# A change to a kernel

A Trainium2 kernel in Tile. Each change is traced through the code before it is run; then its result is given, and at the end why.

## The inputs

From the reference program:

~~~python
D_MODEL = 1024
BATCH = 1
SEQ = 1024
DEPTH = 1
DEC_BATCH = 1
DEC_SEQ = 1024
PAST_LEN = 128
GRID_W = 64
GLA_HEADS = 4
GLA_DK = 64
GLA_DV = 128
GLA_KEY = GLA_HEADS * GLA_DK
GLA_VAL = GLA_HEADS * GLA_DV
GLA_RANK = 16
GLA_TAU = 16.0
GLA_CHUNK = 64
POOL_GROUPS = 4
POOL_GC = 64
POOL_WIDTH = POOL_GROUPS * POOL_GC
POOL_WINDOWS = (2, 4, 8, 16)
NA_HEADS = 4
NA_HD = 64
NA_WIDTH = NA_HEADS * NA_HD
NA_WIN_R = 8
NA_WIN_C = 16
N_BRANCH = 3
D_FF = -(-8 * D_MODEL // (3 * 256)) * 256
DEEPNORM_ALPHA = (2 * DEPTH) ** 0.25
DEEPNORM_BETA = (8 * DEPTH) ** -0.25
LN_EPS = 1e-5
RMS_EPS = 1e-6
IN_SIZES = (GLA_KEY, GLA_KEY, GLA_VAL, GLA_VAL, 2 * GLA_RANK, POOL_WIDTH, 3 * NA_WIDTH, N_BRANCH * D_MODEL)
D_IN = sum(IN_SIZES)
IN_OFFSETS = [int(v) for v in np.cumsum(IN_SIZES)[:-1]]
kernel_name = 'hybrid_gla_pool_natten_encoder'
_first_inputs = setup_inputs
_narrow_inputs = setup_inputs
~~~

The reference program's inputs, by name, type and shape:

~~~text
x_prompt: float32 [1, 1024, 1024]
x_sample: float32 [1, 1024, 1024]
w_in: float32 [1, 1024, 5664]
gla_up_f: float32 [1, 16, 256]
gla_up_b: float32 [1, 16, 256]
gla_bias_f: float32 [1, 256]
gla_bias_b: float32 [1, 256]
gla_norm: float32 [1, 128]
pool_w: float32 [1, 4, 64, 64]
pool_scale: float32 [1, 256]
na_rpb: float32 [1, 4, 15, 31]
w_br_a: float32 [1, 512, 1024]
w_br_b: float32 [1, 256, 1024]
w_br_c: float32 [1, 256, 1024]
w_out: float32 [1, 1024, 1024]
ln1_g: float32 [1, 1024]
ln1_b: float32 [1, 1024]
w_gate: float32 [1, 1024, 2816]
w_up: float32 [1, 1024, 2816]
w_down: float32 [1, 2816, 1024]
ln2_g: float32 [1, 1024]
ln2_b: float32 [1, 1024]
~~~

## The kernel

This version passes the check below. Parts that the changes do not touch are left out, as marked.

~~~python
from collections import deque
import numpy as np
import concourse.bass as bass
import concourse.tile as tile
from concourse import mybir
F32 = mybir.dt.float32
F32R = mybir.dt.float32r
U32 = mybir.dt.uint32
AF = mybir.ActivationFunctionType
ALU = mybir.AluOpType
PSUM = bass.MemoryType.PSUM
DRAM = bass.MemoryType.DRAM
T = 1024
D = 1024
NK = 8
DFF = 2816
NF = DFF // 128
ALPHA = 2.0 ** 0.25
LN_EPS = 1e-5
# ... lines 20 to 29 stand in the diff
class Side:
    def __init__(self):
        self.q = deque()
        self.credit = 0.0
        self.rate = 0.0
    def attach(self, steps, over_us):
        self.q.extend(steps)
        self.rate = len(self.q) / max(over_us, 1e-6)
        self.credit = 0.0
    def tick(self, us):
        self.credit += us * self.rate
        while self.credit >= 1.0 and self.q:
            self.credit -= 1.0
            self.q.popleft()()
    def drain(self):
        while self.q:
            self.q.popleft()()
# ... lines 47 to 57 stand in the diff
    def bank(self, tag="m"):
# ... lines 59 to 106 stand in the diff
            j = 0
            c0 = c0 % 512
        else:
            i, j = k // u["per"], k % u["per"]
        return u["hi"][i][:, j, c0:c0 + n], u["lo"][i][:, j, c0:c0 + n]
    def chunk(self, us, fn, units=(), ahead=AHEAD):
        self.chunks.append(dict(us=us, fn=fn, units=list(units), ahead=ahead))
    def hook(self, fn):
        self.chunk(0.0, fn)
    def run(self):
        order = []
        t = 0.0
        seen = set()
        for c in self.chunks:
            c["t"] = t
# ... lines 122 to 131 stand in the diff
            c["fn"]()
# ... lines 133 to 145 stand in the diff
    def const_gla(self):
        nc, ins, ct, q = self.nc, self.ins, self.ct, self.nc.sync
        self.up = ct([128, 4, 128], "up", F32R)
        raw = self.page("upr")
        raw3 = raw.rearrange("p (h c) -> p h c", h=4)
        nc.vector.memset(raw, 0.0)
        self.zb = ct([128, 4], "zb")
        for i, n in enumerate("fb"):
            for r in range(3):
                q.dma_start(out=raw3[64 * i + 16 * r:64 * i + 16 * r + 16, :, 64 * i:64 * i + 64],
                            in_=ins["gla_up_" + n][0].rearrange("r (h d) -> r h d", h=4))
# ... lines 157 to 164 left out
        def fin():
            nc.scalar.copy(self.up, raw3)
            for p in (32, 96):
                sl = slice(p, p + 32)
                nc.vector.tensor_tensor(out=self.up[sl], in0=raw3[sl], in1=self.up[sl], op=ALU.subtract)
        return [fin]
    def const_gla2(self):
        nc, ins, ct, q = self.nc, self.ins, self.ct, self.nc.sync
# ... lines 173 to 183 left out
    def const_misc(self):
        nc, ins, ct, q = self.nc, self.ins, self.ct, self.nc.sync
# ... lines 186 to 203 left out
        nc, ins, ct, q = self.nc, self.ins, self.ct, self.nc.gpsimd
# ... lines 205 to 233 left out
            def f():
                b = self.bank("s")
                g = self.G[pr][hf][:, j0:j0 + 7, :]
                nc.tensor.matmul(b[:, 0:280], mt[:, 128:256], g.rearrange("p j c -> p (j c)"), start=True, stop=True)
                nc.vector.tensor_copy(g, b[:, 0:280].rearrange("p (j c) -> p j c", j=7))
                bc = lambda x: x.rearrange("p (o c) -> p o c", o=1).to_broadcast([128, 7, 40])
                nc.vector.copy_predicated(g, bc(outm[:, 40 * hf:40 * hf + 40]), bc(mt[:, 0:40]))
            return f
        return [mask] + [fin(pr, hf, j0) for pr in range(2) for hf in range(2) for j0 in (0, 7)]
    def xload(self, s, half, st, hs=(0, 1)):
# ... lines 244 to 264 left out
    def w_cols(self, name, c0, n, k0=0, nk=NK):
        return self.ins[name][0, k0 * 128:(k0 + nk) * 128, c0:c0 + n].rearrange("(k p) c -> p k c", p=128)
    def fm_product(self, b, u, xT, th, last=True):
        for k in range(NK):
            p = xT[k][th]
            self.mm3(b, self.w(u, k, 0, 128), (p.hi, p.lo), k == 0, k == NK - 1)
            if k == 3 or (last and k == 7):
                self.side.tick(12 * MM512)
    def fm_unit(self, S, c0, evac):
        u = self.unit(self.w_cols("w_in", c0, 128), [128, NK, 128])
        for th in range(2):
            def f(th=th):
                b = self.bank("m")
                self.fm_product(b, u, S.xT, th, False)
                evac(b, th)
                self.side.tick(12 * MM512)
            self.chunk(24 * MM512, f, [u])
    def tm_block(self, S, c0, evac):
        us = [self.unit(self.w_cols("w_in", c0, 256, 4 * i, 4), [128, 4, 256]) for i in range(2)]
        def part(tp):
# ... lines 285 to 295 left out
        for tp in range(4):
            self.chunk(24 * MM512, part(tp), us)
    def cv_lr(self, S):
        nc = self.nc
        S.lrT = [None, None]
        S.cv = self.dram.tile([T, 256], F32, tag="cv", name="cv")
        banks = {}
        ks = ((0, 3), (3, 3), (6, 2))
        for hf in range(2):
            if hf:
# ... lines 306 to 314 stand in the diff
                            if i == 0:
                                banks[t] = self.bank("m")
                            for kk in range(n):
                                k = k0 + kk
                                self.mm3(banks[t][:, 0:288], self.xt(S, k, t), self.w(u, kk, 0, 288), k == 0, k == NK - 1)
                            if i == 2:
                                self.cv_evac(S, banks.pop(t), t)
                        self.side.tick(2 * n * 3 * 0.123)
                    self.chunk(2 * n * 3 * 0.123, f, [u], 2.5)
    def cv_evac(self, S, b, t):
# ... lines 325 to 330 left out
        src = b[:, 256:288].rearrange("p (d r) -> p d r", d=2)
# ... lines 332 to 340 left out
        if t % 4 == 3:
            lrp = S.lrp
            def step():
                b2 = self.bank("s")
                for i in range(4):
                    sl = slice(i * 128, i * 128 + 128)
# ... lines 347 to 358 left out
        st = {}
# ... lines 360 to 441 left out
        def f(b, tp):
            p = self.page("v")
            self.nc.scalar.copy(p, b)
            S.v[pr].append(p)
# ... lines 446 to 448 left out
        def f(b, tp):
            t = self.page("ogt")
            nc.scalar.activation(t, b, AF.Tanh, scale=0.5)
            nc.vector.scalar_tensor_tensor(out=t, in0=t, scalar=1.0, in1=b, op0=ALU.add, op1=ALU.mult)
            t4 = t.rearrange("p (i c) -> p i c", c=128)
            g = self.gn.rearrange("p (o c) -> p o c", o=1).to_broadcast([128, 4, 128])
            nc.gpsimd.tensor_tensor(out=t4, in0=t4, in1=g, op=ALU.mult)
            S.og[pr].append(t)
# ... lines 457 to 460 left out
        st = {}
# ... lines 462 to 465 left out
            def f():
                b = self.bank("s")
                for j in range(4 * b_, 4 * b_ + 4):
                    nc.tensor.transpose(b[:, (j % 4) * 128:(j % 4) * 128 + 128], blk(S.k[h], j), self.ident)
                p = self.page("kt")
                nc.scalar.copy(p, b)
                st.setdefault("kt", []).append(p)
# ... lines 473 to 554 left out
        S.ya = [[None, None] for _ in range(4)]
        steps = []
# ... lines 557 to 586 left out
        steps = []
        S.yb = [[None, None] for _ in range(2)]
# ... lines 589 to 632 left out
        def f(b, th):
            p = self.page("cq")
            self.nc.scalar.activation(p, b, AF.Copy, scale=-0.125)
            S.cq[pr].append(p)
        return f
    def ck_evac(self, S, pr):
        def f(b, th):
            hi, lo = self.page("ckh", F32R), self.page("ckl", F32R)
            self.split_psum(b, hi, lo)
            S.ck[pr].append(Pair(hi, lo))
# ... lines 643 to 645 left out
        S.cvh = []
# ... lines 647 to 653 left out
        st = {}
        S.yc[pr] = [None, None]
# ... lines 656 to 754 left out
            def f():
                if g < 16:
                    score(g)
                    if g + 2 < 16:
                        prep(g + 2)
                if 0 <= g - 2 < 16:
                    transp(g - 2)
                if 0 <= g - 3 < 16:
                    pv(g - 3)
            return f
        return load, [lambda: (prep(0), prep(1))] + [step(g) for g in range(19)]
    def gate_branch(self, S, br, wname, nk, get_y, first, last):
        nc = self.nc
        per = 512 // (nk * 128)
        ub = None
        for f_ in range(NK):
            if f_ % per == 0:
                ub = self.unit(self.w_cols(wname, f_ * 128, 128 * per, 0, nk), [128, nk, 128 * per])
            ug = self.unit(self.w_cols("w_in", O_GATE + br * D + f_ * 128, 128), [128, NK, 128])
            for th in range(2):
                def f(f_=f_, th=th, ub=ub, ug=ug):
# ... lines 776 to 781 left out
                    ys = get_y()
# ... lines 783 to 792 left out
                    if last:
                        hi, lo = self.page("mh", F32R), self.page("ml", F32R)
                        nc.scalar.activation(hi, m, AF.Copy, scale=0.5)
                        nc.vector.scalar_tensor_tensor(out=lo, in0=m, scalar=0.5, in1=hi, op0=ALU.mult, op1=ALU.subtract)
                        S.m[f_][th] = Pair(hi, lo)
                        if f_ == NK - 1:
                            for k in range(NK):
                                S.xT[k][th] = None
                    if f_ == NK - 1 and th == 1:
                        ys.clear()
                self.chunk((24 + 3 * nk) * MM512, f, [ub, ug])
# ... lines 804 to 853 stand in the diff
            pgs = []
            for h in range(2):
                p = self.page("lnb")
                self.nc.gpsimd.dma_start(out=p, in_=self.ins[name + v][0:1, h * 512:(h + 1) * 512].to_broadcast([128, 512]))
                pgs.append(p)
            S.ln.append(pgs)
# ... lines 860 to 866 stand in the diff
        mv = self.tiny([128, 3], "mv")
        nc.vector.bn_aggr(out=mv[:, 0:2], in_=S.bst.pop(t))
        nc.gpsimd.tensor_scalar(out=mv[:, 2:3], in0=mv[:, 1:2], scalar1=LN_EPS, scalar2=None, op0=ALU.add)
        nc.gpsimd.tensor_tensor(out=mv[:, 2:3], in0=mv[:, 2:3], in1=self.mhalf[:, 0:1], op=ALU.pow)
        S.mv[t] = mv
    def ln_norm(self, pgs, mv):
        for p in pgs:
            self.nc.vector.tensor_scalar(out=p, in0=p, scalar1=mv[:, 0:1], scalar2=mv[:, 2:3], op0=ALU.subtract, op1=ALU.mult)
    def ln1_step(self, S, t, ts):
        if t in ts:
            for h in range(2):
# ... lines 878 to 884 stand in the diff
            src = S.acc[4 * th + i][k // 4][:, (k % 4) * 128:(k % 4) * 128 + 128]
# ... lines 886 to 979 stand in the diff
            self.nc.vector.scalar_tensor_tensor(out=p, in0=p, scalar=S.mv[t][:, 0:1], in1=S.ln[0][h],
                                                op0=ALU.subtract, op1=ALU.mult)
    def ln2_norm(self, S, t, last):
        nc, mv = self.nc, S.mv[t]
        nc.vector.scalar_tensor_tensor(out=mv[:, 0:1], in0=mv[:, 0:1], scalar=-1.0, in1=mv[:, 2:3], op0=ALU.mult, op1=ALU.mult)
        for p in S.acc[t][1 if last else 0:]:
            nc.scalar.activation(p, p, AF.Identity, scale=mv[:, 2:3], bias=mv[:, 0:1])
    def ln2_out(self, S, s, t, last):
        nc = self.nc
        mv = S.mv.pop(t)
# ... lines 990 to 998 left out
        S.acc[t] = None
    def build(self):
        side, n = self.side, len(self.xs)
        Ss = [State() for _ in range(n)]
        for s, S in enumerate(Ss):
            self.sequence(Ss, s)
        self.run()
        side.drain()
    def start(self, S):
        nc = self.nc
        self.ident = self.ct([128, 128], "ident")
# ... lines 1010 to 1020 stand in the diff
        self.advance(0.5)
        for f in first[3:]:
            f()
        gate = self.tiny([128, 1], "gate", 1)
        nc.gpsimd.tensor_copy(gate, st[7, 1][:, 0:1])
        self.early = self.const_gla()
        self.more = self.const_na() + self.const_gla2()
        self.side.attach(self.xt_steps(S, 1, st), 11.0)
    def sequence(self, Ss, s):
        S, n, side, hook = Ss[s], len(self.xs), self.side, self.hook
        first, last = s == 0, s == n - 1
# ... lines 1032 to 1035 left out
        def after_cv():
            side.drain()
            steps = [f for z in zip(self.z_steps(S, 0), self.z_steps(S, 1)) for f in z]
            steps = [lambda: None] * 2 + steps
            if first:
                steps = self.early + steps + self.more
# ... lines 1042 to 1049 left out
        def na0():
            side.drain()
# ... lines 1052 to 1058 left out
        def na1():
            side.drain()
# ... lines 1061 to 1076 left out
        def g0():
            side.drain()
            side.attach(gla(0) + self.pool_steps(S) + [f for z in zip(self.z_steps(S, 2), self.z_steps(S, 3)) for f in z], 100.0)
        hook(g0)
        self.gate_branch(S, 2, "w_br_c", 2, lambda: S.yc, True, False)
        hook(side.drain)
# ... lines 1083 to 1085 left out
        self.tm_block(S, O_OG + 256, self.og_evac(S, 1))
        hook(lambda: side.attach(gla(1) + self.gla_y_steps(S), 98.0))
        self.gate_branch(S, 1, "w_br_b", 2, lambda: S.yb, False, False)
        hook(side.drain)
# ... lines 1090 to 1095 stand in the diff
            if not last:
                self.xload(s + 1, 0, st)
# ... lines 1098 to 1131 stand in the diff
        self.lr_steps = []
        self.c2, self.eq, self.ek = {}, {}, {}
        self.q = [[] for _ in range(4)]
        self.k = [[] for _ in range(4)]
        self.v = [[], []]
        self.og = [[], []]
        self.ya_tok = [[] for _ in range(4)]
        self.pseg = [None, None]
        self.cq = [[], []]
        self.ck = [[], []]
        self.yc = [None, None]
        self.m = [[None, None] for _ in range(NK)]
# ... lines 1144 to 1153 stand in the diff
    w2 = np.ones((128, 128), np.float32) + ident
    lt = (i[:, None] < i[None, :]).astype(np.float32)
    rev = -((i[:, None] // 32 == i[None, :] // 32) & (i[:, None] % 32 + i[None, :] % 32 == 31)).astype(np.float32)
    kc = np.arange(40)[None, :]
    outside = np.zeros((128, 80), np.float32)
    for hf in range(2):
        c0 = np.clip(32 * hf + i % 32 - 8, 0, 48)[:, None] - 24 * hf
        outside[:, 40 * hf:40 * hf + 40] = (kc < c0) | (kc >= c0 + 16)
    rc = np.zeros((128, 2, 16), np.float32)
    for g, w in enumerate((2, 4, 8, 16)):
        t = np.concatenate([np.arange(8), np.arange(T - 8, T)])
# ... lines 1165 to 1170 left out
def kernel(**inputs):
# ... lines 1172 to 1182 left out
    ys = [nc.dram_tensor(f"out_{i}", (1, T, D), _mybir.dt.float32, kind="ExternalOutput").ap() for i in range(2)]
# ... lines 1184 to 1187 left out
~~~

## The check

Each version is built for the chip and then run in the instruction-level simulator with its race detector on. The run must end, and the outputs must be finite and agree with the reference within bounds. A version can fail by a data race, a semaphore race, a deadlock, NaN or inf, wrong values, a read of memory that it has not written, or a refusal by the build. The simulator fills memory that was never written with NaN and refuses most reads of bytes that still belong to an earlier tile. Tile gives a tile its slot at its first write; tiles of one tag take their slots in the order in which the code first writes them, while other ready work may be reordered; a deadlock over slots is found when the kernel is built. The race detector takes semaphore waits and drains, with what follows from them, as order. Queue order serves between TensorE's matmuls and transposes, except in the row-tile case below; on another engine it does not order a compute instruction's write after an earlier compute instruction's read, whatever the distance. It also counts as data races, when nothing orders them, two engines on one PSUM bank and 32-partition quadrant, reads included; two matmuls from different row tiles of one tiling mode into one bank and quadrant; and two Pool instructions in which different Q7 cores both read or both write the same 16 partitions, the cores being counted from each operand's start partition. A wait on an engine's compute instruction covers its earlier compute instructions. Most reads of SBUF or PSUM bytes last written under another tensor's name are refused, padding included.

## Change 1, to the kernel above

~~~diff
--- before.py
+++ after.py
@@ -20,10 +20,12 @@
 RMS_EPS = 1e-6
 O_Q, O_K, O_V, O_OG, O_LR, O_PIN, O_CQ, O_CK, O_CV, O_GATE = 0, 256, 512, 1024, 1536, 1568, 1824, 2080, 2336, 2592
 BIG = 1e30
-MM512 = 0.216
-NPAGES = 88
-NRAW = 3
+MM512 = 0.227
+NPAGES = 94
+NRAW = 7
+NP = NF // 2
 AHEAD = 0.5
+PREP = 7.0
 class Pair:
     def __init__(self, hi, lo):
         self.hi, self.lo = hi, lo
@@ -47,11 +49,14 @@
 class Kernel:
     def __init__(self, tc, ins, xs, ys, pools):
         self.tc, self.nc, self.ins, self.xs, self.ys = tc, tc.nc, ins, xs, ys
-        self.const, self.pgp, self.rawp, self.small, self.ps, self.dram = pools
+        self.const, self.pgp, self.small, self.ps, self.dram = pools
         self.side = Side()
         self.order = []
+        self.raws = []
         self.n_dma = 0
+        self.n_prep = 0
         self.n_split = 0
+        self.n_done = 0
         self.chunks = []
     def page(self, name, dt=F32):
         return self.pgp.tile([128, 512], dt, tag="pg", name=name)
@@ -59,48 +64,80 @@
         return self.ps.tile([128, 512], F32, tag=tag, name="ps_" + tag)
     def tiny(self, shape, name, bufs=4):
         return self.small.tile(shape, F32, tag=name, name=name, bufs=bufs)
-    def mm3(self, out, a, b, start, stop):
+    def mm3(self, out, a, b, start, stop, **kw):
         mm = self.nc.tensor.matmul
-        mm(out, a[0], b[0], start=start, stop=False)
-        mm(out, a[0], b[1], start=False, stop=False)
-        mm(out, a[1], b[0], start=False, stop=stop)
+        mm(out, a[0], b[0], start=start, stop=False, **kw)
+        mm(out, a[0], b[1], start=False, stop=False, **kw)
+        mm(out, a[1], b[0], start=False, stop=stop, **kw)
     def split_psum(self, ps, hi, lo):
         self.nc.scalar.copy(hi, ps)
         self.nc.vector.tensor_tensor(out=lo, in0=ps, in1=hi, op=ALU.subtract)
     def unit(self, src, shape):
-        u = dict(src=src, shape=shape)
-        return u
-    def dma_unit(self, u):
-        _, a, b = u["shape"]
-        raw = self.rawp.tile([128, a, b], F32, tag="raw", name="raw")
-        if u.get("multi"):
-            for src, c0, n in u["src"]:
-                self.nc.sync.dma_start(out=raw[:, :, c0:c0 + n], in_=src)
-        else:
-            self.nc.sync.dma_start(out=raw, in_=u["src"])
-        u["raw"] = raw
-    def split_unit(self, u):
-        nc = self.nc
-        _, a, b = u["shape"]
+        _, a, b = shape
         per = max(1, 512 // b)
-        raw = u.pop("raw")
-        his, los = [], []
-        a0 = 0
-        while a0 < a:
+        raws = []
+        for a0 in range(0, a, per):
             n = min(per, a - a0)
             for b0 in range(0, b, 512):
                 w = min(512, b - b0)
-                hi = self.page("wh", F32R)
-                lo = self.page("wl", F32R)
-                hv = hi[:, 0:n * w].rearrange("p (a b) -> p a b", a=n)
-                lv = lo[:, 0:n * w].rearrange("p (a b) -> p a b", a=n)
-                rv = raw[:, a0:a0 + n, b0:b0 + w]
-                nc.scalar.copy(hv, rv)
-                nc.vector.tensor_tensor(out=lv, in0=rv, in1=hv, op=ALU.subtract)
-                his.append(hv)
-                los.append(lv)
-            a0 += n
-        u["hi"], u["lo"], u["per"], u["nb"] = his, los, per, (b + 511) // 512
+                if isinstance(src, list):
+                    part = [(x[:, a0:a0 + n, :], c0, c) for x, c0, c in src]
+                else:
+                    part = [(src[:, a0:a0 + n, b0:b0 + w], 0, w)]
+                raws.append(dict(src=part, n=n, w=w))
+        return dict(raws=raws, per=per, nb=(b + 511) // 512)
+    def quartet_units(self, src):
+        blocks = {}
+        for k, j in ((1, 1), (2, 1), (1, 2), (2, 2)):
+            ap = src(k, j)
+            n, w = ap.shape[1], ap.shape[2]
+            blocks[k, j] = dict(src=[(ap, 0, w)], n=n, w=w)
+        q = dict(blocks=blocks, tmp={})
+        use = {1: ((1, 1),), 2: ((2, 1),), 6: ((1, 1), (1, 2), (2, 2)), 5: (), 7: ((1, 2), (2, 2)), 4: ((2, 1),), 3: ((2, 2),)}
+        return {i: dict(raws=[blocks[x] for x in use[i]], q=q, i=i) for i in use}
+    def dma_raw(self, r):
+        raw = self.page("raw")[:, 0:r["n"] * r["w"]].rearrange("p (a b) -> p a b", a=r["n"])
+        for src, c0, n in r["src"]:
+            self.nc.sync.dma_start(out=raw[:, :, c0:c0 + n], in_=src)
+        r["raw"] = raw
+    def split(self, src, shape=None):
+        hi, lo = self.page("wh", F32R), self.page("wl", F32R)
+        if shape is not None:
+            n = shape * src.shape[2]
+            hi, lo = (x[:, 0:n].rearrange("p (a b) -> p a b", a=shape) for x in (hi, lo))
+        self.nc.scalar.copy(hi, src)
+        self.nc.vector.tensor_tensor(out=lo, in0=src, in1=hi, op=ALU.subtract)
+        return hi, lo
+    def prepare(self, u):
+        if "q" not in u:
+            return
+        q, i = u["q"], u["i"]
+        B = lambda k, j: q["blocks"][k, j]["raw"]
+        tmp, a = q["tmp"], q["blocks"][1, 1]["n"]
+        def comb(name, x, y):
+            p = self.page("wt").rearrange("p (a b) -> p a b", a=a)
+            self.nc.gpsimd.tensor_tensor(out=p, in0=x, in1=y, op=ALU.subtract)
+            tmp[name] = p
+            return p
+        if i == 6:
+            comb(6, B(2, 2), comb(5, B(1, 2), B(1, 1)))
+        elif i == 7:
+            comb(7, B(2, 2), B(1, 2))
+        elif i == 4:
+            comb(4, B(2, 1), tmp[6])
+        elif i != 5:
+            tmp[i] = B(*{1: (1, 1), 2: (2, 1), 3: (2, 2)}[i])
+    def split_unit(self, u):
+        if "q" in u:
+            q = u["q"]
+            src = q["tmp"][u["i"]]
+            u["op"] = self.split(src, q["blocks"][1, 1]["n"])
+            return
+        u["hi"], u["lo"] = [], []
+        for r in u["raws"]:
+            hi, lo = self.split(r.pop("raw"), r["n"])
+            u["hi"].append(hi)
+            u["lo"].append(lo)
     def w(self, u, k, c0, n):
         if u["nb"] > 1:
             i = k * u["nb"] + c0 // 512
@@ -122,10 +159,20 @@
             for u in c["units"]:
                 if id(u) not in seen:
                     seen.add(id(u))
-                    u["t"] = t
+                    u["t"] = t - u.get("lead", 0.0)
                     order.append(u)
             t += c["us"]
+        order.sort(key=lambda u: u["t"])
         self.order = order
+        known = {}
+        for u in order:
+            for r in u["raws"]:
+                if id(r) not in known:
+                    known[id(r)] = len(self.raws)
+                    r["users"] = 0
+                    self.raws.append(r)
+                r["users"] += 1
+            u["need"] = 1 + max([known[id(r)] for r in u["raws"]], default=-1)
         for c in self.chunks:
             if c["us"]:
                 self.advance(c["t"] + c["us"] + c["ahead"])
@@ -133,13 +180,33 @@
     def advance(self, upto):
         order = self.order
         while self.n_split < len(order) and order[self.n_split]["t"] <= upto:
-            self.fetch(self.n_split + 1)
-            self.split_unit(order[self.n_split])
+            u = order[self.n_split]
+            self.advance_prep(self.n_split + 1)
+            self.split_unit(u)
             self.n_split += 1
-        self.fetch(min(len(order), self.n_split + NRAW))
+            for r in u["raws"]:
+                r["users"] -= 1
+            while self.n_done < self.n_dma and not self.raws[self.n_done]["users"]:
+                self.n_done += 1
+        n = self.n_split
+        while n < len(order) and order[n]["t"] <= upto + PREP:
+            n += 1
+        self.advance_prep(n)
+        self.fetch(min(len(self.raws), self.n_done + NRAW))
+    def advance_prep(self, n):
+        while self.n_prep < n:
+            u = self.order[self.n_prep]
+            if "q" in u:
+                self.fetch(u["need"])
+                self.prepare(u)
+            elif self.n_prep == self.n_split:
+                self.fetch(u["need"])
+            else:
+                break
+            self.n_prep += 1
     def fetch(self, n):
         while self.n_dma < n:
-            self.dma_unit(self.order[self.n_dma])
+            self.dma_raw(self.raws[self.n_dma])
             self.n_dma += 1
     def ct(self, shape, name, dt=F32):
         return self.const.tile(shape, dt, tag=name, name=name)
@@ -306,9 +373,8 @@
                 self.hook(self.side.drain)
             for i, (k0, n) in enumerate(ks):
                 src = self.ins["w_in"][0, k0 * 128:(k0 + n) * 128, :]
-                u = dict(src=[(src[:, O_CV:O_CV + 256].rearrange("(k p) c -> p k c", p=128), 0, 256),
-                              (src[:, O_LR:O_LR + 32].rearrange("(k p) c -> p k c", p=128), 256, 32)],
-                         shape=[128, n, 288], multi=True)
+                u = self.unit([(src[:, O_CV:O_CV + 256].rearrange("(k p) c -> p k c", p=128), 0, 256),
+                               (src[:, O_LR:O_LR + 32].rearrange("(k p) c -> p k c", p=128), 256, 32)], [128, n, 288])
                 for j in range(2):
                     def f(i=i, j=j, k0=k0, n=n, u=u, hf=hf):
                         for t in (4 * hf + 2 * j, 4 * hf + 2 * j + 1):
@@ -804,50 +870,44 @@
     def wout(self, S, s):
         nc = self.nc
         S.acc = [[None, None] for _ in range(8)]
-        S.x1T = [[None, None] for _ in range(NK)]
-        S.st1 = {}
+        S.x1f = {}
+        S.xop = {i: [None] * 4 for i in range(1, 8)}
+        S.x1d = self.dram.tile([T, D], F32, tag="x1d", name="x1d")
+        S.x1e = self.dram.tile([T, D], F32, tag="x1e", name="x1e")
         banks = {}
         self.hook(lambda: self.ln_bcast(S, "ln1"))
-        for th in range(2):
-            for ch in range(2):
-                for i in range(4):
-                    src = self.ins["w_out"][0, i * 256:(i + 1) * 256, ch * 512:(ch + 1) * 512].rearrange("(k p) c -> p k c", p=128)
-                    u = self.unit(src, [128, 2, 512])
-                    def f(th=th, ch=ch, i=i, u=u):
-                        for tt in range(4):
-                            t = 4 * th + tt
-                            if i == 0:
-                                banks[tt] = self.bank("m")
-                                if ch == 0:
-                                    S.acc[t] = []
-                                p = self.page("acc")
-                                nc.sync.dma_start(out=p, in_=self.xs[s][0, t * 128:(t + 1) * 128, ch * 512:(ch + 1) * 512])
-                                S.acc[t].append(p)
-                            for kk in range(2):
-                                k = 2 * i + kk
-                                mp = S.m[k][th]
-                                sl = slice(tt * 128, tt * 128 + 128)
-                                self.mm3(banks[tt], (mp.hi[:, sl], mp.lo[:, sl]), self.w(u, kk, 0, 512), k == 0, k == NK - 1)
-                            if tt % 2 == 1:
-                                self.side.tick(12 * MM512)
-                            if i == 3:
-                                a = S.acc[t][ch]
-                                nc.vector.scalar_tensor_tensor(out=a, in0=a, scalar=ALPHA, in1=banks.pop(tt), op0=ALU.mult, op1=ALU.add)
-                        if i == 3 and ch == 1:
-                            for k in range(NK):
-                                S.m[k][th] = None
-                            nop = lambda: None
-                            ts = range(4 * th, 4 * th + 4)
-                            steps = [lambda t=t: self.ln1_step(S, t, ts) for t in range(4 * th, 4 * th + 5)]
-                            steps += [nop] if th == 0 else []
-                            trs = [lambda k=k: self.x1_transpose(S, k, th) for k in range(NK)]
-                            res = [lambda t=t: self.ln1_res(S, t) for t in ts]
-                            if th == 0:
-                                self.side.attach(steps + trs + res, 41.0)
-                            else:
-                                self.side.attach(steps, 7.0)
-                                self.late = [nop] * 4 + trs + res
-                    self.chunk(24 * MM512, f, [u])
+        for ch in range(2):
+            us = []
+            for i in range(4):
+                src = self.ins["w_out"][0, i * 256:(i + 1) * 256, ch * 512:(ch + 1) * 512].rearrange("(k p) c -> p k c", p=128)
+                us.append(self.unit(src, [128, 2, 512]))
+                us[-1]["lead"] = (0.5 if ch else 0.1) * (3 - i) * 24 * MM512
+            for t in range(8):
+                def f(ch=ch, t=t, us=us):
+                    th, tt = t // 4, t % 4
+                    b = self.bank("m")
+                    if ch == 0:
+                        S.acc[t] = []
+                    a = self.page("acc")
+                    nc.sync.dma_start(out=a, in_=self.xs[s][0, t * 128:(t + 1) * 128, ch * 512:(ch + 1) * 512])
+                    S.acc[t].append(a)
+                    sl = slice(tt * 128, tt * 128 + 128)
+                    for k in range(NK):
+                        mp = S.m[k][th]
+                        self.mm3(b, (mp.hi[:, sl], mp.lo[:, sl]), self.w(us[k // 2], k % 2, 0, 512), k == 0, k == NK - 1)
+                        if k % 2 == 1:
+                            self.side.tick(6 * MM512)
+                    nc.vector.scalar_tensor_tensor(out=a, in0=a, scalar=ALPHA, in1=b, op0=ALU.mult, op1=ALU.add)
+                    self.ln_stats(S, t, ch)
+                    if ch == 1 and t:
+                        self.ln_norm(S.acc[t - 1], S.mv.pop(t - 1))
+                    if ch == 1 and t == 4:
+                        self.side.attach([lambda k=k: self.x1_first(S, k) for k in range(NK)], 19.0)
+                    if ch == 1 and t == 7:
+                        self.ln_norm(S.acc[t], S.mv.pop(t))
+                        x2 = self.x1_second(S)
+                        self.side.attach([lambda: self.ln1_spill(S, 0)] + x2[:10] + [lambda: self.ln1_spill(S, 1)] + x2[10:], 20.0)
+                self.chunk(24 * MM512, f, us, 2.0)
     def ln_bcast(self, S, name):
         S.ln = []
         for v in ("_g", "_b"):
@@ -860,7 +920,7 @@
     def ln_stats(self, S, t, h):
         nc = self.nc
         if h == 0:
-            S.bst[t] = self.tiny([128, 2, 6], "bst")
+            S.bst[t] = self.tiny([128, 2, 6], "bst", 9)
         nc.vector.bn_stats(out=S.bst[t][:, h, :], in_=S.acc[t][h])
         if h == 0:
             return
@@ -878,7 +938,7 @@
                 self.ln_stats(S, t, h)
         if t - 1 in ts:
             self.ln_norm(S.acc[t - 1], S.mv.pop(t - 1))
-    def x1_transpose(self, S, k, th):
+    def x1_page(self, S, k, th):
         nc = self.nc
         b = self.bank("s")
         for i in range(4):
@@ -886,94 +946,282 @@
             nc.tensor.transpose(b[:, i * 128:i * 128 + 128], src, self.ident)
         x = self.page("x1f")
         nc.scalar.activation(x, b, AF.Identity, scale=self.g1[:, k:k + 1], bias=self.b1[:, k:k + 1])
+        S.x1f[k, th] = x
+        return x
+    def x1_operand(self, S, i, k, src):
         hi, lo = self.page("x1h", F32R), self.page("x1l", F32R)
-        nc.scalar.copy(hi, x)
-        nc.vector.tensor_tensor(out=lo, in0=x, in1=hi, op=ALU.subtract)
-        S.x1T[k][th] = Pair(hi, lo)
-    def ln1_res(self, S, t):
-        nc = self.nc
-        for h in range(2):
+        self.nc.scalar.copy(hi, src)
+        self.nc.vector.tensor_tensor(out=lo, in0=src, in1=hi, op=ALU.subtract)
+        S.xop[i][k] = (hi, lo)
+    def x1_first(self, S, k):
+        self.x1_operand(S, 1 + k // 4, k % 4, self.x1_page(S, k, 0))
+    def x1_second(self, S):
+        f, tmp = S.x1f, {}
+        def comb(e, x, y, op):
+            p = self.page("x1s")
+            e.tensor_tensor(out=p, in0=x, in1=y, op=op)
+            return p
+        def s2(k):
+            def g():
+                a21, a22 = self.x1_page(S, k, 1), self.x1_page(S, k + 4, 1)
+                tmp[1, k] = comb(self.nc.vector, a21, a22, ALU.add)
+            return g
+        def s2b(k):
+            def g():
+                tmp[2, k] = comb(self.nc.vector, tmp[1, k], f[k, 0], ALU.subtract)
+                self.x1_operand(S, 6, k, tmp[2, k])
+            return g
+        def s1(k):
+            def g():
+                tmp[3, k] = comb(self.nc.gpsimd, f.pop((k, 0)), f.pop((k, 1)), ALU.subtract)
+                self.x1_operand(S, 5, k, tmp.pop((1, k)))
+            return g
+        def s3(k):
+            def g():
+                self.x1_operand(S, 7, k, tmp.pop((3, k)))
+                tmp[4, k] = comb(self.nc.gpsimd, f.pop((k + 4, 0)), tmp.pop((2, k)), ALU.subtract)
+            return g
+        def s4(k):
+            def g():
+                self.x1_operand(S, 4, k, f.pop((k + 4, 1)))
+                self.x1_operand(S, 3, k, tmp.pop((4, k)))
+            return g
+        r = range(4)
+        first = [g for z in zip([s2(k) for k in r] + [lambda: None], [lambda: None] + [s2b(k) for k in r]) for g in z]
+        return first + [s1(k) for k in r] + [s3(k) for k in r] + [s4(k) for k in r]
+    def ln1_spill(self, S, th):
+        for t in range(4 * th, 4 * th + 4):
+            for h in range(2):
+                self.nc.sync.dma_start(out=S.x1d[t * 128:(t + 1) * 128, h * 512:(h + 1) * 512], in_=S.acc[t][h])
+            S.acc[t] = None
+    def ln1_res(self, S, t, h):
+        nc = self.nc
+        at = lambda d: d[t * 128:(t + 1) * 128, h * 512:(h + 1) * 512]
+        st = {}
+        def load():
+            st["p"] = self.page("res")
+            nc.sync.dma_start(out=st["p"], in_=at(S.x1d))
+        def scale():
+            p = st["p"]
+            nc.gpsimd.tensor_tensor(out=p, in0=p, in1=S.ln[0][h], op=ALU.mult)
+            nc.gpsimd.tensor_tensor(out=p, in0=p, in1=S.ln[1][h], op=ALU.add)
+        def store():
+            nc.sync.dma_start(out=at(S.x1e), in_=st.pop("p"))
+        return [load, scale, store]
+    USE = (1, 2, 6, 5, 7, 4, 3)
+    def product_order(self, n, first=1):
+        out = []
+        def emit(*x):
+            if x not in out and x[0] < n:
+                out.append(x)
+        for q in range(first):
+            emit(q, 1)
+            emit(q, 2)
+        for q in range(n):
+            if q == n - 1 and first == 1:
+                for i in (1, 5, 6, 2, 7, 3, 4):
+                    emit(q, i)
+                break
+            for i in (1, 2, 6, 5, 7):
+                emit(q, i)
+            emit(q + 1, 6 if (q + 1, 1) in out else 1)
+            emit(q, 4)
+            emit(q, 3)
+        return out
+    def strassen_banks(self, Q, i, tag="m"):
+        name = {1: "X", 6: "X", 7: "X", 4: "X", 2: "Z", 5: "W", 3: "W"}[i]
+        start = i in (1, 2, 5)
+        if start:
+            Q[name] = self.bank(tag)
+        return Q[name], start
+    def copy_out(self, b, name):
+        p = self.page(name)
+        self.nc.scalar.copy(p, b)
+        return p
+    def gate_up(self, S, at_end):
+        nc = self.nc
+        qs = []
+        for p in range(NP):
+            for n in ("w_gate", "w_up"):
+                src = lambda k, j: self.w_cols(n, (2 * p + j - 1) * 128, 128, 4 * k - 4, 4)
+                qs.append(dict(p=p, gate=n == "w_gate", ops=self.quartet_units(src)))
+        S.ad = [self.dram.tile([128, 4, 14, 128], F32, tag=f"a{p}", name=f"a{p}") for p in range(NP)]
+        si = {}
+        def out(Q, c, src):
+            if Q["gate"]:
+                p = src if src is not Q.get("X") else self.page("si")
+                nc.scalar.activation(p, src, AF.Silu)
+                si[Q["p"], c] = p
+            else:
+                p = si[Q["p"], c]
+                nc.vector.tensor_tensor(out=p, in0=p, in1=src, op=ALU.mult)
+        def add(page, b):
+            nc.vector.tensor_tensor(out=page, in0=page, in1=b, op=ALU.add)
+            return page
+        def product(n, Q, i):
+            def f():
+                b, start = self.strassen_banks(Q, i, "s" if n == 3 and i == 1 else "m")
+                wh, wl = Q["ops"][i]["op"]
+                for k in range(4):
+                    self.mm3(b, (wh[:, k, :], wl[:, k, :]), S.xop[i][k], start and k == 0, k == 3, skip_group_check=True)
+                    if k == 1:
+                        self.side.tick(6 * MM512)
+                Q["ops"][i].pop("op")
+                if i == 1:
+                    Q["s1"] = self.copy_out(b, "s1")
+                elif i == 2:
+                    out(Q, 11, add(Q.pop("s1"), Q.pop("Z")))
+                elif i == 6:
+                    Q["u2"] = self.copy_out(b, "u2")
+                elif i == 7:
+                    u3 = self.copy_out(b, "u3")
+                    out(Q, 22, add(u3, Q["W"]))
+                elif i == 4:
+                    out(Q, 21, Q["X"])
+                    Q.pop("X")
+                elif i == 3:
+                    out(Q, 12, add(Q.pop("u2"), Q.pop("W")))
+                    if not Q["gate"]:
+                        p = Q["p"]
+                        steps = self.a_steps(S, p, {c: si.pop((p, c)) for c in (11, 12, 21, 22)})
+                        if p < 8:
+                            r = [self.ln1_res(S, p, h) for h in range(2)]
+                            steps += [r[0][0], r[1][0], r[0][1], r[1][1], r[0][2], r[1][2]]
+                        self.side.attach(steps, 30.0)
+                self.side.tick(6 * MM512)
+            return f
+        for j, (n, i) in enumerate(self.product_order(2 * NP, 4)):
+            if j == 8:
+                self.hook(self.side.drain)
+            if (n, i) == (2 * NP - 1, 6):
+                self.hook(at_end)
+            self.chunk(12 * MM512, product(n, qs[n], i), [qs[n]["ops"][i]], 5.0)
+    def a_steps(self, S, p, a):
+        nc = self.nc
+        tmp = {}
+        def comb(x, y, op):
+            t = self.page("as")
+            nc.vector.tensor_tensor(out=t, in0=x, in1=y, op=op)
+            return t
+        def operand(i):
+            def f():
+                if i == 1:
+                    src = a[11]
+                elif i == 2:
+                    src = a[12]
+                elif i == 6:
+                    tmp[1] = comb(a[21], a[22], ALU.add)
+                    src = tmp[2] = comb(tmp[1], a[11], ALU.subtract)
+                elif i == 5:
+                    src = tmp.pop(1)
+                elif i == 7:
+                    src = comb(a.pop(11), a.pop(21), ALU.subtract)
+                elif i == 4:
+                    src = a.pop(22)
+                else:
+                    src = comb(a.pop(12), tmp.pop(2), ALU.subtract)
+                tmp["o", i] = self.split(src)
+            return f
+        def store(i):
+            def f():
+                o = 2 * self.USE.index(i)
+                for j, x in enumerate(tmp.pop(("o", i))):
+                    nc.sync.dma_start(out=S.ad[p][:, :, o + j, :], in_=x.bitcast(F32).rearrange("p (t c) -> p t c", t=4))
+            return f
+        nop = lambda: None
+        return [g for z in zip([operand(i) for i in self.USE] + [nop], [nop] + [store(i) for i in self.USE]) for g in z]
+    def down(self, S, s, last, before_last, on_tail, finish):
+        nc = self.nc
+        def row(p):
+            w = self.ins["w_down"][0]
+            return lambda k, j: w[(2 * p + k - 1) * 128:(2 * p + k) * 128, (j - 1) * 512:j * 512].rearrange("p (o c) -> p o c", o=1)
+        parts = [[0, 1], [2, 3], [4], [5, 6], [7, 8], [9, 10]]
+        qs = []
+        before = MM512 * 21 * 2
+        for part in parts:
+            ops = [self.quartet_units(row(p)) for p in part]
+            for j, i in enumerate(self.USE):
+                for o in ops:
+                    o[i]["lead"] = before * 0.8 * (7 - j) / 7
+            before = MM512 * 21 * 4 * len(part)
+            for t in range(4):
+                qs.append(dict(part=part, t=t, ops=ops, first=part is parts[0], last=part is parts[-1], end=t == 3))
+        def load(Q):
+            def f():
+                if Q["first"]:
+                    for t in (Q["t"], Q["t"] + 4):
+                        S.acc[t] = [self.page("acc") for _ in range(2)]
+                        for h in range(2):
+                            nc.sync.dma_start(out=S.acc[t][h], in_=S.x1e[t * 128:(t + 1) * 128, h * 512:(h + 1) * 512])
+                Q["a"] = []
+                for p in Q["part"]:
+                    pgs = []
+                    for g in range(4):
+                        n = 4 if g < 3 else 2
+                        pg = self.page("a", F32R)[:, 0:n * 128].rearrange("p (o c) -> p o c", o=n)
+                        nc.sync.dma_start(out=pg.bitcast(F32), in_=S.ad[p][:, Q["t"], 4 * g:4 * g + n, :])
+                        pgs.append(pg)
+                    Q["a"].append(pgs)
+            return f
+        def late(f=None):
+            if pend:
+                pend.popleft()()
+            if f is not None:
+                pend.append(f)
+        pend = deque()
+        def add(Q, t, h, b, e=None):
             a = S.acc[t][h]
-            nc.gpsimd.tensor_tensor(out=a, in0=a, in1=S.ln[0][h], op=ALU.mult)
-            nc.gpsimd.tensor_tensor(out=a, in0=a, in1=S.ln[1][h], op=ALU.add)
-    def ffn(self, S, s, before_last, on_tail, finish):
-        nc = self.nc
-        parts = [[2 * p, 2 * p + 1] for p in range(NF // 2 - 2)] + [list(range(NF - 4, NF))]
-        S.a = {}
-        prev = None
-        first = [True] * 16
-        def gu(f_, th, ug, uu):
+            if Q["first"] and e is None:
+                nc.vector.scalar_tensor_tensor(out=a, in0=a, scalar=ALPHA, in1=b, op0=ALU.mult, op1=ALU.add)
+            else:
+                (e or nc.vector).tensor_tensor(out=a, in0=a, in1=b, op=ALU.add)
+        def product(Q, i):
             def f():
-                bg = self.bank("m")
-                bu = self.bank("m")
-                for b, u in ((bg, ug), (bu, uu)):
-                    self.fm_product(b, u, S.x1T, th, b is bg)
-                    if b is bg:
-                        x = self.page("si")
-                        nc.scalar.activation(x, bg, AF.Silu)
-                nc.vector.tensor_tensor(out=x, in0=x, in1=bu, op=ALU.mult)
-                hi, lo = self.page("ah", F32R), self.page("al", F32R)
-                nc.scalar.copy(hi, x)
-                nc.vector.tensor_tensor(out=lo, in0=x, in1=hi, op=ALU.subtract)
-                S.a[f_, th] = Pair(hi, lo)
-                self.side.tick(12 * MM512)
-                if f_ == NF - 1:
-                    for k in range(NK):
-                        S.x1T[k][th] = None
-            return f
-        def down_group(part, uds, t, c):
-            def f():
-                b = self.bank("s")
-                n = len(part)
-                for i, f_ in enumerate(part):
-                    p = S.a[f_, t // 4]
-                    sl = slice((t % 4) * 128, (t % 4) * 128 + 128)
-                    self.mm3(b, (p.hi[:, sl], p.lo[:, sl]), self.w(uds[i], 0, c * 512, 512), i == 0, i == n - 1)
-                a = S.acc[t][c]
-                i = 2 * t + c
-                if first[i]:
-                    first[i] = False
-                    nc.vector.scalar_tensor_tensor(out=a, in0=a, scalar=ALPHA, in1=b, op0=ALU.mult, op1=ALU.add)
-                else:
-                    nc.vector.tensor_tensor(out=a, in0=a, in1=b, op=ALU.add)
-                if c == 1 and t % 4 == 3:
-                    for f_ in part:
-                        S.a.pop((f_, t // 4))
+                n = len(Q["part"])
+                b, start = self.strassen_banks(Q, i)
+                o = 2 * self.USE.index(i)
+                for j in range(n):
+                    pg = Q["a"][j][o // 4]
+                    self.mm3(b, (pg[:, o % 4, :], pg[:, o % 4 + 1, :]), [x[:, 0, :] for x in Q["ops"][j][i]["op"]],
+                             start and j == 0, j == n - 1, skip_group_check=True)
+                t = Q["t"]
+                if i == 1:
+                    Q["s1"] = self.copy_out(b, "s1")
+                elif i == 2:
+                    add(Q, t, 0, Q.pop("Z"))
+                    add(Q, t, 0, Q.pop("s1"), nc.vector)
+                elif i == 6:
+                    Q["u2"] = self.copy_out(b, "u2")
+                elif i == 5:
+                    add(Q, t + 4, 1, Q["W"])
+                elif i == 7:
+                    u3 = self.copy_out(b, "u3")
+                    late(lambda: add(Q, t + 4, 1, u3, nc.gpsimd if n == 1 or Q["last"] else nc.vector))
+                elif i == 4:
+                    late()
+                    add(Q, t + 4, 0, Q.pop("X"))
+                    if Q["last"]:
+                        finish(t + 4)
+                elif i == 3:
+                    late()
+                    add(Q, t, 1, Q.pop("W"))
+                    add(Q, t, 1, Q.pop("u2"), nc.vector if Q["last"] else nc.gpsimd)
+                    if Q["last"]:
+                        finish(t)
                 self.side.tick(3 * n * MM512)
             return f
-        for pi, part in enumerate(parts):
-            groups = []
-            if prev is not None:
-                groups = [down_group(prev[0], prev[1], t, c) for t in range(8) for c in range(2)]
-            us = [[self.unit(self.w_cols(n, f_ * 128, 128), [128, NK, 128]) for n in ("w_gate", "w_up")] for f_ in part]
-            todo = [(fi, th) for fi in range(len(part)) for th in range(2)]
-            if pi == 0:
-                todo.sort(key=lambda x: x[1])
-            gi = 0
-            for i, (fi, th) in enumerate(todo):
-                if pi == 0 and i == 1:
-                    self.hook(lambda: (self.side.drain(), self.side.attach(self.late, 10.0)))
-                if pi == 0 and i == 2:
-                    self.hook(self.side.drain)
-                if pi == len(parts) - 1 and i == len(todo) - 1:
-                    self.hook(before_last)
-                self.chunk(48 * MM512, gu(part[fi], th, *us[fi]), us[fi])
-                n = min(len(groups), len(groups) * (i + 1) // 4)
-                while gi < n:
-                    self.chunk(3 * len(prev[0]) * MM512, groups[gi], prev[1])
-                    gi += 1
-            uds = [self.unit(self.ins["w_down"][0, f_ * 128:(f_ + 1) * 128, :].rearrange("p (o c) -> p o c", o=1), [128, 1, 1024])
-                   for f_ in part]
-            prev = (part, uds)
-        part, uds = prev
-        self.hook(on_tail)
-        for t in range(8):
-            for c in range(2):
-                g = down_group(part, uds, t, c)
-                def f(g=g, t=t, c=c):
-                    g()
-                    finish(t, c)
-                self.chunk(3 * len(part) * MM512, f, uds, 2.5)
+        yield load(qs[0])
+        loaded = 1
+        for n, i in self.product_order(len(qs)):
+            Q = qs[n]
+            while loaded < len(qs) and loaded <= n + 1:
+                self.hook(load(qs[loaded]))
+                loaded += 1
+            if Q["last"] and i == 1 and Q["t"] == 0:
+                self.hook(before_last)
+            if Q["last"] and i == 5 and Q["end"]:
+                self.hook(on_tail)
+            self.chunk(3 * len(Q["part"]) * MM512, product(Q, i), [o[i] for o in Q["ops"]], 2.0)
     def ln2_pre(self, S, t):
         for h in (0, 1) if t == 7 else (0,):
             p = S.acc[t][h]
@@ -1010,11 +1258,11 @@
         nc.scalar.dma_start(out=self.ident, in_=self.ins["c_ident"])
         st = {}
         self.xload(0, 0, st, (0,))
-        self.fetch(1)
+        self.fetch(2)
         self.xload(0, 0, st, (1,))
-        self.fetch(2)
+        self.fetch(4)
         self.xload(0, 1, st)
-        self.fetch(3)
+        self.fetch(NRAW)
         first = self.xt_steps(S, 0, st)
         for f in first[0:3]:
             f()
@@ -1090,6 +1338,7 @@
         self.gate_branch(S, 0, "w_br_a", 4, lambda: S.ya, False, True)
         self.wout(S, s)
         st, post = {}, []
+        order = [0, 4, 1, 5, 2, 6, 3, 7]
         def before_last():
             side.drain()
             self.ln_bcast(S, "ln2")
@@ -1098,34 +1347,38 @@
         def on_tail():
             if not last:
                 self.xload(s + 1, 1, st)
-                side.attach(self.xt_steps(Ss[s + 1], 0, st) + self.xt_steps(Ss[s + 1], 1, st), 36.0)
-        def finish(t, c):
-            self.ln_stats(S, t, c)
-            if c == 1:
-                if 0 < t < 7:
-                    self.ln2_norm(S, t - 1, last)
-                if 1 < t < 7:
-                    self.ln2_out(S, s, t - 2, last)
-                if t == 7:
-                    post.extend([lambda: (self.ln2_norm(S, 6, last), self.ln2_out(S, s, 5, last)),
-                                 lambda: (self.ln2_norm(S, 7, last), self.ln2_out(S, s, 6, last)),
-                                 lambda: self.ln2_out(S, s, 7, last)])
-        def finish_last(t, c):
-            if c == 0 and t:
-                self.ln2_norm(S, t - 1, last)
-            if c == 1 and t == 7:
-                self.ln2_out(S, s, t - 1, last)
-            self.ln_stats(S, t, c)
-            if c == 1:
-                self.ln2_pre(S, t)
-                if 0 < t < 7:
-                    self.ln2_out(S, s, t - 1, last)
-                if t == 7:
-                    self.ln2_out(S, s, t, last)
-        self.ffn(S, s, before_last, on_tail, finish_last if last else finish)
+                side.attach(self.xt_steps(Ss[s + 1], 0, st), 9.0)
+        def finish(t):
+            if t > 3:
+                return
+            def stats(t):
+                self.ln_stats(S, t, 0)
+                self.ln_stats(S, t, 1)
+                if last:
+                    self.ln2_pre(S, t)
+            steps = [lambda: stats(t), lambda: stats(t + 4),
+                     lambda: self.ln2_norm(S, t, last), lambda: self.ln2_norm(S, t + 4, last),
+                     lambda: self.ln2_out(S, s, t, last), lambda: self.ln2_out(S, s, t + 4, last)]
+            if t < 3:
+                side.attach(steps, 9.0)
+            else:
+                post.extend(steps)
+        def finish_last(t):
+            if t not in (3, 7):
+                finish(t)
+                return
+            self.ln_stats(S, t, 0)
+            self.ln_stats(S, t, 1)
+            self.ln2_pre(S, t)
+            if t != 7:
+                self.ln2_norm(S, t, last)
+            self.ln2_out(S, s, t, last)
+        down = self.down(S, s, last, before_last, on_tail, finish_last if last else finish)
+        self.gate_up(S, next(down))
+        list(down)
         hook(side.drain)
         if not last:
-            hook(lambda: side.attach(post, 8.0))
+            hook(lambda: side.attach(post + self.xt_steps(Ss[s + 1], 1, st), 20.0))
 class State:
     def __init__(self):
         self.xT = [[None, None] for _ in range(NK)]
@@ -1144,10 +1397,10 @@
         self.mv, self.bst = {}, {}
 def encoder_kernel(tc, ins, xs, ys):
     with tc.tile_pool(name="const", bufs=1) as const, tc.tile_pool(name="pg", bufs=NPAGES) as pgp, \
-            tc.tile_pool(name="raw", bufs=NRAW) as rawp, tc.tile_pool(name="small", bufs=4) as small, \
+            tc.tile_pool(name="small", bufs=4) as small, \
             tc.tile_pool(name="ps", bufs=4, space=PSUM) as ps, tc.tile_pool(name="dr", bufs=2, space=DRAM) as dram:
         with tc.manual_schedule():
-            Kernel(tc, ins, xs, ys, (const, pgp, rawp, small, ps, dram)).build()
+            Kernel(tc, ins, xs, ys, (const, pgp, small, ps, dram)).build()
 def shape_constants():
     i = np.arange(128)
     ident = np.eye(128, dtype=np.float32)
~~~

### Trace

1. Hunks in order.
- Constants: `MM512` 0.227, `NPAGES` 94, `NRAW` 7, new `NP`, `PREP`; pool `raw` goes, so raw weights use tag "pg".
- `mm3` passes `**kw`; `unit` cuts into raws; new `quartet_units`, `prepare`, `split`.
- `run`/`advance`/`advance_prep`/`fetch`: sorted units, per-raw fetch.
- `cv_lr` uses `unit` with a list.
- `wout`: all eight tokens per column half, DRAM `x1d`/`x1e`, tiny "bst" 9 deep.
- `x1_*`, `ln1_spill`, `ln1_res`: operands of a seven-product scheme.
- `gate_up`, `a_steps`, `down`: banks X, Z, W under tag "m", DRAM `a0..a10`.
- Start fetches 2, 4, 7; tail hooks and `finish` rewritten.

2. Space. Before: 88 x 2048 + 3 x 4096 = 192512 bytes per partition (raw maximum `[128,8,128]`, `[128,2,512]` or `[128,1,1024]`, 4 KiB). After: 94 x 2048 = 192512. "bst" adds 5 x 48 bytes before padding. The full total cannot be formed because some constants are left out; growth is tiny.

3. Does the algebra hold? Take A = x (token half, k half), B = W(k, j). `x1_operand`: 1 = A11, 2 = A12, `s2` gives S1 = A21+A22, `s2b` S2 = S1-A11 (operand 6), 5 = S1, 7 = A11-A21, 4 = A22, 3 = A12-S2. `prepare`: T1 = B12-B11, T2 = B22-T1, 7 = B22-B12, 4 = B21-T2 (the negated T4), 3 = B22. Bank X collects P1, +P6 = U2, +P7 = U3, -P4 = C21. Z = P2, so s1+Z = C11. W = P5, so u3+W = C22; then W+P3, plus u2, is C12. This is Winograd's form, signs included. `a_steps` builds the same operands from a[11], a[12], a[21], a[22]. Correct.

4. PSUM accumulation after a read. `start = i in (1, 2, 5)` gives `first_mm` once per bank, and each of X, Z, W is its own 2 KiB bank. The Trainium skill, PSUM page, says a `first_mm` clears bits over the bank and quadrants written, and that later matmuls add where the bit is set; a synchronised mid-group read is allowed. No second group opens in a live bank. The copy of X and the next matmul into X touch one tile, so Tile's tracking orders them.

5. Bank count, four "m" slots. `product_order(22, 4)` begins (0,1),(0,2),(1,1),(1,2),(2,1),(2,2),(3,1),(3,2). X0, X1, X2 stay live, X3 goes to "s" by `n == 3 and i == 1`, and each Z dies at once: peak four. (0,5) takes W0 with X0..X2: four. After (0,4),(0,3) two are free; W1 follows. At q=3, X4 comes while only W3 lives. In `down`, X, Z, W and the next X: four at most. The last quartet, 1,5,6,2,7,3,4, needs X, W, Z. No slot cycle.

6. Are `S.xop` entries filled when the matmuls are emitted? `x1_first` (8 steps over 19 us) attaches at t=4. Tokens 5, 6, 7 tick 3 x 4 x 1.362 = 16.3 us at 0.421 per us: six steps, k=0..5. The new attach makes 26 steps over 20 us, rate 1.3. Product (0,1) needs k=0..3, present. Its two ticks add 1.77 credits each, three steps in all, so k=6 and 7 exist before (0,2). The hook at j == 8 drains before (0,6), the first product that needs a second-stage operand. Each spill follows its transposes in the FIFO. Holds.

7. Who writes DRAM before it is read? `x1d` by `ln1_spill`, drained before the first `ln1_res`, attached for p=0..7. `x1e` for tokens 0 and 4 is stored well before `at_end`, at (21,6). `S.ad[10]` is attached after (21,3) at 30 us; part [9,10] is loaded some twenty quartets later, about 165 us. Slots 2*index cover 0..13 of 14, and groups 4,4,4,2 match `o // 4`, `o % 4`. Legal and written.

8. Raw bookkeeping. Unit 5 has no raws, so `need` is 0; its `tmp[5]` comes from `prepare` of 6, which precedes it both in gate order and in `down`, where leads fall with j. `tmp[6]` is ready before 4. A quartet's raw stays in its block dict; would that hold its slot? Passing code kept `u["hi"]` in `self.order` for ever, so Python references do not hold slots; this also covers the missing `S.m[k][th] = None`.

9. Page peak, which is the deadlock question.
- wout, ch=1, t=7: acc 16, m second half 16, x1f and operands about 24, w_out splits 16, ln 4, raws about 7: 83 or so.
- gate steady: xop 56, ln 4, raws 7, wt 3, splits 8, si and u pages about 3, a-steps 8 to 10: about 90.
- down, last quartet of a two-row part: current operands 28, next about 20, a pages 16, acc 16, raws and wt 5, s1/u2/u3 3: 88.
All lie below 94, but the margin is a few pages and the count is approximate; input transitions lie partly in left-out lines.

10. Alpha and finish order. For first quartets the `e is None` adds are Z at (t,0), W at (t+4,1) on 5, X at (t+4,0), W at (t,1): each accumulator half scaled once, before its other add. `late` runs the u3 add before `finish(t+4)`. In the usual order 4 precedes 3, so `finish(t)` may queue stats for t+4. In the final quartet 3 precedes 4: `finish` only extends `post`, and `finish_last` treats 3 and 7 separately, 7 through `ln2_pre` on both halves. mv tiles live: 2, 6, 3, 7, four of four.

11. Engine legality. Pool reads only SBUF pages: u2, u3, raws, res. VectorE takes one PSUM input per instruction. All operands start at partition 0, so neither quadrants nor Q7 shares clash. The a pages are loaded through `bitcast(F32)` with values already rounded by the split; the Trainium skill does not say whether a builder objects.

12. Weighing. No certain fault appears. The riskiest new access is the page allocation in the gate and down phases; `NPAGES = 94` against about 90 closes it narrowly. A slot deadlock is the leading alternative, then a refusal. The forecast is a pass.

Verdict before the run: it passes the check (chance of passing: 73 in 100).

### Result

The version passed the check. It also gave the right result on a Trainium2 chip.

## Why change 1 passed

A near version deadlocked:

~~~text
DeadlockException: Deadlock detected!
Tile bst_6712 (needed by I-6713, InstBNStats from kernel.py::924) is waiting for a slot of tag 'bst' (without tag= or offset=, a tile's tag is its name) of pool 'small' (bufs=4); all of that tag's slots are held by bst_6592, bst_6622, bst_6652, bst_6682.
If the tiles on a line above must be live at the same time, raise bufs= for their tag or give some of them another tag.
  line 1436, in kernel: with _tile.TileContext(nc) as tc:
~~~

From that version to this one:

~~~diff
--- before.py
+++ after.py
@@ -921,5 +921,5 @@
         nc = self.nc
         if h == 0:
-            S.bst[t] = self.tiny([128, 2, 6], "bst")
+            S.bst[t] = self.tiny([128, 2, 6], "bst", 9)
         nc.vector.bn_stats(out=S.bst[t][:, h, :], in_=S.acc[t][h])
         if h == 0:
@@ -974,5 +974,5 @@
         def s1(k):
             def g():
-                tmp[3, k] = comb(self.nc.vector, f.pop((k, 0)), f.pop((k, 1)), ALU.subtract)
+                tmp[3, k] = comb(self.nc.gpsimd, f.pop((k, 0)), f.pop((k, 1)), ALU.subtract)
                 self.x1_operand(S, 5, k, tmp.pop((1, k)))
             return g
@@ -1136,7 +1136,7 @@
             w = self.ins["w_down"][0]
             return lambda k, j: w[(2 * p + k - 1) * 128:(2 * p + k) * 128, (j - 1) * 512:j * 512].rearrange("p (o c) -> p o c", o=1)
-        parts = [[0]] + [[i, i + 1] for i in range(1, NP, 2)]
+        parts = [[0, 1], [2, 3], [4], [5, 6], [7, 8], [9, 10]]
         qs = []
-        before = MM512 * 21 * 4
+        before = MM512 * 21 * 2
         for part in parts:
             ops = [self.quartet_units(row(p)) for p in part]
@@ -1197,5 +1197,5 @@
                 elif i == 7:
                     u3 = self.copy_out(b, "u3")
-                    late(lambda: add(Q, t + 4, 1, u3, nc.vector))
+                    late(lambda: add(Q, t + 4, 1, u3, nc.gpsimd if n == 1 or Q["last"] else nc.vector))
                 elif i == 4:
                     late()
@@ -1371,5 +1371,6 @@
             self.ln_stats(S, t, 1)
             self.ln2_pre(S, t)
-            self.ln2_norm(S, t, last)
+            if t != 7:
+                self.ln2_norm(S, t, last)
             self.ln2_out(S, s, t, last)
         down = self.down(S, s, last, before_last, on_tail, finish_last if last else finish)
~~~

The place most likely to break is slot lifetime in the rewritten `wout`. Its outer loop is now `for ch in range(2)` with `for t in range(8)` inside, and each chunk calls `self.ln_stats(S, t, ch)`. At `h == 0` that call allocates a "bst" tile. The tile is released only after `bn_aggr` in the `ch == 1` pass, through `S.bst.pop(t)`. All eight tokens are written before the first aggregation, so eight tiles are live together.

`self.tiny([128, 2, 6], "bst", 9)` gives nine slots, one to spare. The `ch == 1` pass allocates no new "bst" tile, so the eight are freed in turn.

The near version kept the default `bufs=4`. Its message says that bst_6712, needed by I-6713 (InstBNStats), waits while bst_6592, bst_6622, bst_6652 and bst_6682 hold every slot. These are likely tokens 4 and 0 to 3: the ids lie 30 apart, which fits one chunk with its 24 matmuls. The releases stand behind the wait in emission order, which `tc.manual_schedule()` makes each engine keep, so the build finds a cycle. The rule, a slot for every tile live at once, is in the message.

The other four differing hunks (a Pool subtract, the row parts, the u3 engine, the `t != 7` test) touch no "bst" slot.

The trace in hindsight. The forecast was right, but no step tested the line that mattered. Step 2 treats "bst" only as bytes (5 x 48, correct), and step 10 counts slots for mv alone; the eight live "bst" tiles against nine slots go unmentioned.

Step 12 misplaces the risk in "The riskiest new access is the page allocation": the near run deadlocked on the "bst" slots instead.

Step 5 overcounts in "X, Z, W and the next X: four at most": in the usual order Z is gone before W starts, and the last quartet has no next X, so `down` holds three. Step 10 overcounts in "mv tiles live: 2, 6, 3, 7": `finish_last` for token 3 ends in `ln2_out`, which pops its mv before token 7 is reached, so at most three are live. Step 11's list of what Pool reads is short: `s1` and `s3` also give it the x1f and x1s pages, which are in SBUF too, so its conclusion stands.

Step 9's page totals are approximate and rest partly on left-out lines; the passing build settles only that 94 pages suffice. Step 8 infers slot release from passing code. The run also settles step 11's `bitcast(F32)` doubt.

To carry over. When a loop swap moves the first and second halves of a per-token statistic into separate passes, count the tiles of each small tag live between allocation and last use, and compare with that tag's `bufs`, not only its bytes.
